# A change to a kernel

A Trainium2 kernel in raw Bass. Each change is traced through the code before it is run; then its result is given, and at the end why.

## The inputs

From the reference program:

~~~python
D_MODEL = 1024
BATCH = 1
SEQ = 256
DEPTH = 1
ATT_Q_HEADS = 8
ATT_KV_HEADS = 2
ATT_HEAD_DIM = 64
WINDOW = 128
ATT_BLOCK = 128
GLA_HEADS = 4
GLA_DK = 64
GLA_DV = 128
GLA_GATE_RANK = 16
GLA_GATE_NORMALIZER = 16.0
GLA_CHUNK = 64
N_EXPERTS = 32
TOP_K = 4
D_EXPERT = 1024
SWIGLU_LIMIT = 7.0
SWIGLU_ALPHA = 1.702
MOE_BLOCK = 128
NORM_EPS = 1e-6
ATT_WIDTH = ATT_Q_HEADS * ATT_HEAD_DIM
ATT_KV_WIDTH = ATT_KV_HEADS * ATT_HEAD_DIM
GLA_K_WIDTH = GLA_HEADS * GLA_DK
GLA_V_WIDTH = GLA_HEADS * GLA_DV
MIX_WIDTH = ATT_WIDTH + GLA_V_WIDTH
IN_SPLITS = (ATT_WIDTH, ATT_KV_WIDTH, ATT_KV_WIDTH, GLA_K_WIDTH, GLA_K_WIDTH, GLA_V_WIDTH, GLA_V_WIDTH, GLA_GATE_RANK)
IN_WIDTH = 2 * ATT_WIDTH + 2 * ATT_KV_WIDTH + 2 * GLA_K_WIDTH + 2 * GLA_V_WIDTH + GLA_GATE_RANK - ATT_WIDTH
HEAD_DIM = 64
NSA_HEADS = 4
NSA_W = NSA_HEADS * HEAD_DIM
NSA_CMP_LEN = 32
NSA_CMP_STRIDE = 16
NSA_CMP_HIDDEN = 256
NSA_SEL_BLOCK = 64
NSA_TOPN = 16
NSA_WINDOW = 512
MOBA_HEADS = 4
BIG = 1e9
def setup_inputs(seed=0):
    out = dict(first_inputs(seed))
    for name, value in second_inputs(seed + 1).items():
        if name != "x":
            out[name + "_2"] = value
    for name, value in third_inputs(seed + 2).items():
        if name != "x":
            out[name + "_3"] = value
    return out
def setup_inputs(seed=0):
    import zlib
    import numpy as np
    out = dict(_drawn_inputs(seed))
    spreads = {}
    factors = {'g_post_mix': 2.821,
     'g_post_ffn': 5.619,
     'sinks': 3.042,
     'b_mlp1': 4.62,
     'b_mlp2': 5.574,
     'c_3': 8.0,
     'w_ada_3': 8.0,
     'b_ada_3': 8.0,
     'norm1_3': 8.0,
     'norm2_3': 8.0,
     'w_in_3': 8.0,
     'w_ret_o_3': 8.0,
     'q_norm_3': 8.0,
     'kv_norm_3': 8.0,
     'w_uq_3': 8.0,
     'w_ukv_3': 8.0,
     'w_mla_o_3': 8.0,
     'w_out_3': 8.0,
     'w_grp_3': 8.0,
     'b_grp_3': 64.0,
     'w_exp_3': 8.0,
     'b_exp_3': 64.0,
     'w1_3': 8.0,
     'w3_3': 8.0,
     'w2_3': 8.0,
     'final_norm_3': 7.933}
    for name, (base, spread) in spreads.items():
        noise = np.random.default_rng([zlib.crc32(name.encode()), seed]).standard_normal(out[name].shape)
        drawn = base * np.exp(spread * noise) if base else spread * noise
        out[name] = __import__('jax').numpy.asarray(drawn.astype(out[name].dtype))
    for name, factor in factors.items():
        out[name] = (out[name] * factor).astype(out[name].dtype)
    return out
~~~

## The kernel

This version passes the check below. Parts that the changes do not touch are left out, as marked.

~~~python
from contextlib import ExitStack
import numpy as np
import concourse.bass as bass
from concourse import mybir
F32 = mybir.dt.float32
ALU = mybir.AluOpType
ACT = mybir.ActivationFunctionType
AX = mybir.AxisListType
P = 128
S = 256
NT = S // P
D = 1024
KT = D // P
# ... lines 14 to 22 left out
BANK = 512
# ... lines 24 to 26 left out
C1 = 32
STRIPS1 = 4
PASSES = E1 + TOP1 * S // C1
# ... lines 30 to 84 left out
    same = np.arange(P)[:, None] // BLK == np.arange(P // BLK)[None, :]
# ... lines 86 to 107 left out
    at, out = [0] * SLOTS, []
# ... lines 109 to 113 left out
def build(nc, I, out, rel_scratch):
    first, end, first_slab, release = product_plan()
    landed = landed_plan()
    with ExitStack() as ctx:
# ... lines 118 to 124 left out
        HTY = sb("HTY", [P, SLAB])
        HT = HTY[:, 0:KT * S].rearrange("p (k s) -> p k s", k=KT)
        Y = HTY[:, KT * S:].rearrange("p (a d) -> p a d", a=NT)
# ... lines 128 to 139 left out
        diag, same = sb("diag", [P, P]), sb("same", [P, P // BLK])
# ... lines 141 to 151 left out
        ps = ctx.enter_context(nc.psum_tensor("ps", [P, 8, BANK], F32))
# ... lines 153 to 158 left out
        def carve(base, *shape):
            n = int(np.prod(shape))
            assert base + n <= 13312, (base, shape)
            return shaped(scr[:, base:base + n], shape)
        b_router, b_route3 = rows[:, 0:32], rows[:, 32:68]
        qn_row, kvn_row = rows[:, 128:512], rows[:, 512:768]
        gla_norm, sinks = rows[:, 768:896], rows[:, 896:904]
        conv_g, conv_b, hgrn_g = rows[:, 1024:1280], rows[:, 1280:1536], rows[:, 1536:1792]
        iota = rows[:, 1792:1792 + NIOTA]
        cvec = shaped(cols[:, 0:16], (2, KT))
        b_gate = cols[:, 16:18]
        conv_bias = cols[:, 18:20]
        tab = cols[0:33, 24:32]
        cmp_pe = shaped(cols[:, 32:64], (2, 16))
        csil = shaped(cols[:, 64:80], (2, KT))
        var, std, rstd = stat[:, 64:80], stat[:, 80:96], stat[:, 96:112]
        moment = stat[:, 0:64]
        bnst = stat[:, 128:140]
        att_stat = [{n: stat[:, 144 + 32 * b + 4 * i:148 + 32 * b + 4 * i]
                     for i, n in enumerate(("max", "shift", "sum", "inv", "sink"))} for b in range(2)]
        relv = Y[0:8, 1, 0:BANK]
        onehot = Y[0:33, 1, BANK:2 * BANK]
        slab_landed = [sem(f"slab_landed{i}") for i in range(SLOTS)]
        product_ready, product_free = sem("product_ready"), sem("product_free")
        consts_landed, first_landed = sem("consts_landed"), sem("first_landed")
        vec_landed = [sem(f"vec_landed{i}") for i in range(GVSLOTS)]
        vec_used = sem("vec_used")
        zeros_ready = sem("zeros_ready")
        rel_stored, rel_landed = sem("rel_stored"), sem("rel_landed")
        moe1_params_landed = sem("moe1_params_landed")
        block2_params_landed, tables_landed = sem("block2_params"), sem("tables")
        x_landed, stored = sem("x_landed"), sem("stored")
        dve_step, act_step = sem("dve_step"), sem("act_step")
        var_ready, std_ready = sem("var_ready"), sem("std_ready")
        cond_ready, h1_ready, loglog_ready = (sem(n) for n in ("cond_ready", "h1_ready", "loglog_ready"))
        mix_ready, h2_ready, route_shift, route_exp, gates_ready = (sem(n) for n in (
            "mix_ready", "h2_ready", "route_shift", "route_exp", "gates_ready"))
        m1 = {n: sem("m1_" + n) for n in (
            "counted", "listed", "masked", "pick", "pick_back", "gather", "slots_read", "turn_tokens", "gather_read", "back", "back_read",
            "up", "up_read", "glu", "sig", "hidden", "turn", "turn_read", "gates_turned", "gates_read", "down_begun", "down", "down_read",
            "scatter", "sum", "sum_read", "step")}
        m1_slab_used = [sem(f"m1_slab_used{j}") for j in range(3)]
        m1_landed = [sem(f"m1_landed{i}") for i in range(6)]
        m1_row_landed = sem("m1_row_landed")
        m3 = {n: sem("m3_" + n) for n in (
            "counted", "listed", "masked", "pick", "pick_back", "gather", "gather_read", "up", "sil", "hidden", "turn",
            "turn_read", "down", "down_read", "back", "back_read", "sum", "sum_read", "step")}
        m3_landed = [sem(f"m3_landed{i}") for i in range(6)]
        x1_ready, blocks_ready, conv_gated, conv_ready, convln_ready, keep_ready, log_ready = (sem(n) for n in (
            "x1_ready", "blocks_ready", "conv_gated", "conv_ready", "convln_ready", "keep_ready", "log_ready"))
        y2_ready, relu_ready, x2_ready, u1_ready, cq_ready, rope_ready = (sem(n) for n in (
            "y2_ready", "relu_ready", "x2_ready", "u1_ready", "cq_ready", "rope_ready"))
        ret_scores, ret_decayed, ret_out, ret_copied, ret_ready, mlarope_ready = (sem(n) for n in (
            "ret_scores", "ret_decayed", "ret_out", "ret_copied", "ret_ready", "mlarope_ready"))
        ret_gated, merge_ready, u2_ready, final_ready, mla_ready, convsilu_ready = (sem(n) for n in (
            "ret_gated", "merge_ready", "u2_ready", "final_ready", "mla_ready", "convsilu_ready"))
        att = {n: sem("att_" + n) for n in (
            "scores", "scores_read", "shift", "probs", "turned", "turned_copied", "out", "out_read", "sink")}
        lin = {n: sem("lin_" + n) for n in (
            "cum", "qdiff", "qexp", "queries", "kexp", "keys", "keys_used", "ddiff", "dexp", "sub", "diag", "diag_used", "tiles",
            "merged", "out", "read")}
        sS, sP, sPT = carve(6400, 4, S), carve(7424, 4, S), carve(8448, 2, 4, P)
        BIASR, BIASCR, flip = carve(6400, 8, S), carve(8448, NT, 4, NCMP), carve(8704, P)
        ada_bias = [scr[0:6 * D // P, col:col + P] for col in (6144, 5120)]
        ada_quarters = carve(6272, P), carve(5248, P)
        Q1, AV = carve(0, 4, S), carve(1024, NT, P)
        GQ, GK = carve(1280, 2, S), carve(1792, 2, S)
        GVV, GG = carve(2304, NT, BANK), carve(3328, NT, BANK)
        GA, GZ, GL, CUM = carve(4352, S), carve(4608, 2, S), carve(5120, 2, S), carve(5632, 2, S)
        b1row = scr[:, 0:BANK]
# ... lines 229 to 235 stand in the diff
        rcur, gcur = carve(5760, NT), carve(5762, NT)
        EPASS, ESTEPS, EMORE = carve(5764, E1), carve(5796, S // C1), carve(3392, E1, S // C1)
        OFFSET1, START1, PASSED1 = carve(3648, PASSES + 2), carve(3714, PASSES + 2), carve(7084, PASSES + 2, E1)
        WORK = carve(3780, END1)
        gatesT = scr[0:E1, 5804:6060]
        b2row = scr[0:E1, 6060:7084]
        m1_slabs = [shaped(ring[:, j, :], (2, 2 * F1)) for j in range(3)] + [
            MOD[:, 1:5, :].rearrange("p (k m) d -> p k (m d)", k=2), shaped(HTY[:, :], (4, D)), carve(9216, 4, D)]
        GLA_KD = carve(10496, 2, 2, S)
        LQ = carve(6400, 2, NBLK, BLK)
        GLA_AT = carve(12032, 4, S), carve(4608, 4, P)
        GLA_LD, HG_LD = carve(10496, 2, PART, S), carve(5376, 2, PART, S)
        flat_h = H.rearrange("p a d -> p (a d)")
        QS, LQS = shaped(flat_h[:, 0:768], (2, 3, 2, NBLK * PART)), shaped(flat_h[:, 768:1152], (2, 3, NBLK, PART))
        OFFS = shaped(flat_h[:, 1152:1280], (4, P // BLK, PART))
        KS = shaped(HTY[:, 0:1536], (3, 2, S))
        Q2, QM = carve(0, 2, S), carve(512, 2, S)
        VS, VW, VM = carve(1024, NT, 64), carve(1152, NT, 64), carve(1280, NT, S)
        GN = carve(1792, NT, 12)
        KCT, BLOCKS, CHID = carve(1824, 2, S), carve(2336, 2, 16, NCMP), carve(2816, 2, 2, NCMP)
        VC = carve(2880, 64)
        CMID = carve(12032, 2, P)
        cmp_b1 = [scr[32 * (kv + 1):32 * (kv + 1) + 1, 13056:13312] for kv in range(2)]
        cw2, pww = carve(12288, 2, 2, 64), carve(12544, 2, S)
        convrow = scr[0:CONVW, 13056:13312]
        convw = carve(2944, 2, 32)
        CA, CG, CACC = carve(3520, 2, CONVW - 1 + S), carve(4096, 2, S), carve(4608, 2, S)
        CTOK, CSIL = carve(3520, NT, S), carve(4608, 2, S)
        QH, FH, IH, GH = carve(9472, 2, S), carve(9984, 2, S), carve(10496, NT, S), carve(11008, NT, S)
        HCUM, HLOG = carve(11520, 2, S), carve(4096, 2, S)
        ONSA = carve(12032, 4, 64)
        HG_KD, LQ2 = carve(0, 2, 2, S), carve(1024, 2, NBLK, BLK)
        HG_AT = carve(1824, 4, S), carve(3520, 4, P)
        FFT = carve(0, 32, S)
        RQ, RK = carve(0, 8, S), carve(2048, 8, S)
        RV, RG = carve(4096, NT, D), carve(6144, NT, D)
        RTMP = carve(8192, 2, 4, S)
        RT = carve(8192, 4, 2, S)
        CQ, CKV, KPE = carve(10240, NT, 384), carve(11008, NT, S), carve(11520, 2, S)
        CQT, CKVT = carve(12032, 3, S), carve(12800, 2, S)
        MG1, MG2 = carve(0, NT, D), MOD[:, 0:2, :]
        QNT, QPE, KNT, VV = carve(0, 8, S), carve(2048, 2, 4, S), carve(4096, 8, S), carve(9472, NT, D)
        YM = carve(0, NT, D)
        LR, LE = carve(0, NT, 36), carve(72, NT, 36)
        GE, MASK3 = carve(144, NT, E3), carve(208, NT, E3)
        LOGITS3, CHOSEN3 = carve(272, NT, 49), carve(370, NT, 49)
        INGROUP, BEST3 = carve(468, NT, 38), carve(544, NT, 38)
        TOPG, TOPE = carve(620, NT, 8), carve(636, NT, 8)
        GSEL, GPEN = carve(652, NT, G3), carve(660, NT, G3)
        MASKED3 = carve(668, 3 * E3)
        EPLACE3 = carve(764, NT, E3)
        QCOUNT, QSTEPS, QMORE = carve(828, QUADS), carve(836, S // C3), carve(844, QUADS, S // C3)
        PASSED, START3 = carve(908, PASSES3 + 2, QUADS), carve(1116, PASSES3 + 2)
        OFFSET3, WORK3 = carve(1142, PASSES3 + 2), carve(1168, WORK_COLUMNS - COUNT3)
        rcur3, gcur3 = carve(1203, NT, JOBS), carve(1211, NT, JOBS)
        PICK3, PICKG3 = carve(1280, NT, SLOTS3), carve(1536, NT, SLOTS3)
        PT3 = carve(1792, S)
        XG3, hT3 = carve(5120, KT, SLOTS3), carve(6144, 2, SLOTS3)
        sil3, aS3 = carve(6400, F3), carve(6656, F3)
        YS3 = carve(6912, D)
        m3_slabs = [shaped(v.rearrange("p k n -> p (k n)"), (2, KT, F3)) for v in m1_slabs[0:4]] + [
            shaped(v.rearrange("p k n -> p (k n)"), (4, D)) for v in m1_slabs[4:]]
        units = []
        def unit(kind, tile, group, nk, width):
            units.append((kind, tile, group, nk, width))
        for t in range(NT):
            for grp in range(2):
                unit("window", t, grp, P * (t + 1), 64)
        for t in range(NT):
# ... lines 305 to 344 left out
        def _(sp):
# ... lines 346 to 371 left out
            def expert_slab(e, j):
                sp.dma_start(m1_slabs[j], I["w_mlp1"][0][e][2 * P * j:2 * P * (j + 1), :].rearrange("(p k) n -> p k n", p=P)).then_inc(m1_landed[j], 16)
# ... lines 374 to 407 left out
            for half in range(2):
                load(s, slot(s, KT, 64, 2560)[:, :, 32 * half:32 * half + 32],
                     kpn(w3[:, 4736 + 32 * (1 - half):4768 + 32 * (1 - half)]))
            column_slabs(w3, [4800, 5312, 5824, 6336, 6848])
            column_slabs(I["w_ret_o_3"][0], [0, 512, 1024])
            for grp in range(2):
# ... lines 414 to 416 left out
                for half in range(2):
                    dst = shaped(ring[:, s % SLOTS, 2304:3072], (3, 4, 64))[:, :, :, 32 * half:32 * half + 32]
                    c = P + 32 * (1 - half)
# ... lines 420 to 458 left out
        def _(pool):
# ... lines 460 to 516 left out
            def expert_slab(e, j):
                pool.dma_start(m1_slabs[j].rearrange("p (t k) n -> p t k n", t=2),
# ... lines 519 to 523 left out
            pool.dma_start(b2row, I["b_mlp2"][0]).then_inc(moe1_params_landed, 16)
# ... lines 525 to 550 left out
        def _(pe):
# ... lines 552 to 565 left out
            def turn(src, ready=None):
                for a in range(NT):
                    if ready is not None:
                        pe.wait_ge(ready, a + 1)
                    for half in range(2):
                        b = bank()
                        for k in range(4):
                            mm = pe.transpose(b[:, P * k:P * (k + 1)], src[:, a, P * (4 * half + k):P * (4 * half + k + 1)],
# ... lines 574 to 585 left out
            def features(cols_of, rhs=HT, nk=KT, m=P):
                b = bank()
                for i, c in enumerate(cols_of):
                    if isinstance(c, tuple):
                        for k in range(nk):
                            for half in range(2):
                                mm = pe.matmul(b[64 * half:64 * half + 64, S * i:S * (i + 1)], c[half](k), rhs[:, k, :],
# ... lines 593 to 719 left out
                    for h in range(4):
                        for kt in range(a + 1):
                            w = AT[0][:, h, P * a:P * (a + 1)] if kt == 0 else AT[1][:, h, :]
                            mm = pe.matmul(ps[:, 4 + a, h * dv:(h + 1) * dv], w, v[:, kt, h * dv:(h + 1) * dv],
                                           start=kt == 0, stop=kt == a)
                mm.then_inc(lin["out"], 1)
            pe.wait_ge(first_landed, 16 * n_first)
            pe.wait_ge(cond_ready, 1)
            for i in range(4):
                modulation("ada1a", 0, i)
            pe.wait_ge(consts_landed, 16 * n_consts)
            pe.wait_ge(zeros_ready, 5)
            b = bank()
            close(pe.matmul(b[0:8, :], tab, onehot, start=True, stop=True))
            turn(H, h1_ready)
            pe.wait_ge(product_free, end["h1T"])
            s = first_slab["in1"]
            weights(s)
            w = slot(s, KT, BANK)
            features([col(w, 0), col(w, P)])
            features([col(w, 2 * P), col(w, 3 * P)])
            weights(s + 1)
            w = slot(s + 1, KT, BANK)
            features([twice(w, 0), twice(w, 64)])
            tokens(lambda k: w[:, k, P:2 * P], P)
            features([col(w, S), col(w, S + P)])
            weights(s + 2)
            w2 = slot(s + 2, KT, BANK)
            features([col(w2, 0), col(w2, P)])
            tokens(lambda k: w2[:, k, S:2 * S], S)
            weights(s + 3)
            w3 = slot(s + 3, KT, BANK)
            tokens(lambda k: w3[:, k, 0:S], S)
            tokens(lambda k: w3[:, k, S:2 * S], S)
            weights(s + 4)
            w4 = slot(s + 4, KT, 272)
            tokens(lambda k: w4[:, k, 0:S], S)
            features([col(w4, S, 16)], m=16)
            b = bank()
            pe.wait_ge(product_free, end["in1"])
            for c in range(2):
                mm = pe.matmul(b[:, S * c:S * (c + 1)], wgu[:, P * c:P * (c + 1)], GA[0:16, :], start=True, stop=True)
            close(mm)
            pe.wait_ge(rel_landed, 16 * (1 + 4 * NT))
            for i in range(4):
                b = bank()
                close(pe.matmul(b, flip, BIASR[:, 2 * i:2 * i + 2, :], start=True, stop=True))
            b = bank()
            close(pe.matmul(b[:, 0:NT * 4 * NCMP], flip, BIASCR, start=True, stop=True))
            def rest_of_modulation(i):
                for x in range(2):
                    modulation("ada1b", 0, 4 + 2 * i + x)
            attention(0, n_window, rest_of_modulation)
            linear_attention(0, GLA_KD, GLA_LD, GLA_AT, GVV, P)
            pe.wait_ge(mix_ready, 1)
            turn(Y)
            pe.wait_ge(product_free, end["mix1T"])
            wide_by_tile("out1")
            turn(H, h2_ready)
            pe.wait_ge(product_free, end["h2T"])
            tokens(lambda k: wr1[:, k, :], E1)
            pe.wait_ge(m1["masked"], 1)
            b = bank()
            for a in range(NT):
                pe.matmul(b[:, E1 * a:E1 * (a + 1)], tri[:, :], MASK[:, a, :], start=True, stop=a == 0)
                if a == 1:
                    pe.matmul(b[:, E1:2 * E1], ones[:, 0:P], MASK[:, 0, :], start=False, stop=True)
            for a in range(NT):
                mm = pe.matmul(b[:, 2 * E1:3 * E1], ones[:, 0:P], MASK[:, a, :], start=a == 0, stop=a == 1)
# ... lines 789 to 794 stand in the diff
                    mm = pe.transpose(ps[0:E1, 7, P * a:P * (a + 1)], GT[:, a, :], ident[:, :])
# ... lines 796 to 805 stand in the diff
                    pe.wait_ge(m1["gather_read"], n)
                for a in range(NT):
                    for q in range(STRIPS1):
                        mm = pe.matmul(ps[C1 * q:C1 * (q + 1), 3, 0:S], PICK[:, a, :], H[:, a, S * q:S * (q + 1)],
                                       start=a == 0, stop=a == NT - 1)
                mm.then_inc(m1["gather"], 1)
            def turn_tokens(n):
                pe.wait_ge(m1["slots_read"], n + 1)
                for i in range(2):
                    mm = pe.transpose(ps[:, 3, P * i:P * (i + 1)], XS[:, i:S:2], ident[:, :])
                mm.then_inc(m1["turn_tokens"], 1)
            def back(n):
                pe.wait_ge(m1["pick_back"], n + 1)
                for a in range(NT):
                    mm = pe.transpose(ps[:, 2, S + P * a:S + P * (a + 1)], PICKG[:, a, :, :].rearrange("p t c -> p (t c)"),
                                      ident[:, :])
                mm.then_inc(m1["back"], 1)
            def up(n, b, e):
                if b == 0 and not (isinstance(n, int) and n == 0):
                    pe.wait_ge(m1["up_read"], n)
                for j in (2 * b, 2 * b + 1):
                    if j == 3:
                        pe.wait_ge(m1_row_landed, 16 * e + 16)
                    pe.wait_ge(m1_landed[j], 16 * e + 16)
                    for i in range(2):
                        for c in range(STRIPS1):
                            mm = pe.matmul(ps[C1 * c:C1 * (c + 1), 0, :], XG[:, 2 * j + i, :],
                                           m1_slabs[j][:, i, BANK * c:BANK * (c + 1)], start=j + i == 0, stop=False)
                    if j < 3:
                        mm.then_inc(m1_slab_used[j], 1)
                if b == 1:
                    for c in range(STRIPS1):
                        mm = pe.matmul(ps[C1 * c:C1 * (c + 1), 0, :], ones[32 * c:32 * c + 1, 0:C1], b1row[32 * c:32 * c + 1, :],
                                       start=False, stop=True)
                    mm.then_inc(m1["up"], 1)
            def turn_hidden(n):
                pe.wait_ge(m1["hidden"], n + 1)
                pe.wait_ge(m1["back_read"], n + 1)
                for i in range(2):
                    mm = pe.transpose(ps[:, 2, P * i:P * (i + 1)], aS[:, i:S:2], ident[:, :])
                mm.then_inc(m1["turn"], 1)
            def down(n, e):
# ... lines 848 to 869 stand in the diff
            def expert_pass(n, e, e_before):
                pe.wait_ge(m1["gather_read"], n + 1)
                up(n, 0, e)
                turn_hidden(n - 1)
                gather(n + 1)
                down(n - 1, e_before)
                turn_tokens(n + 1)
                up(n, 1, e)
                scatter(n - 1)
                back(n)
            pe.sem_inc(m1["scatter"], 1)
            pe.wait_ge(product_free, end["rank1"])
            gather(0)
            turn_tokens(0)
            pe.wait_ge(m1["gather_read"], 1)
            up(0, 0, 0)
            up(0, 1, 0)
            start_sums()
            gather(1)
            turn_tokens(1)
            back(0)
            pe.wait_ge(m1["listed"], 1)
            n_passes = pe.value_load(work[0:1, 0:1], min_val=E1, max_val=PASSES)
            with pe.Fori(1, n_passes) as n:
                expert_pass(n, expert_of(n), expert_of(n - 1))
            turn_hidden(n_passes - 1)
            down(n_passes - 1, expert_of(n_passes - 1))
            scatter(n_passes - 1, last=True)
            pe.wait_ge(x1_ready, 1)
            pe.wait_ge(block2_params_landed, 96)
            turn(X)
            b = bank()
            for c in range(2):
                mm = pe.transpose(b[:, 32 * c:32 * c + CONVW], convrow[:, P * c:P * (c + 1)], ident[0:CONVW, 0:CONVW])
            close(mm)
            pe.wait_ge(product_free, end["x1T"])
            s = first_slab["in2"]
            weights(s)
            w = slot(s, KT, BANK)
            features([col(w, 0), col(w, P)])
            features([twice(w, 256), twice(w, 320)])
            features([twice(w, 384)])
            tokens(lambda k: w[:, k, 448:512], 64)
            weights(s + 1)
            w1 = slot(s + 1, KT, 396)
            features([twice(w1, 0)])
            tokens(lambda k: w1[:, k, 64:140], 76)
            features([col(w1, 140), col(w1, 268)])
            for i in range(4):
                weights(s + 2 + i)
                wi = slot(s + 2 + i, KT, BANK)
                if i < 3:
                    features([col(wi, 0), col(wi, P)])
                if i in (1, 2):
                    features([col(wi, S), col(wi, S + P)])
                if i == 3:
                    tokens(lambda k: wi[:, k, 0:S], S)
                if i in (0, 3):
                    tokens(lambda k: wi[:, k, S:2 * S], S)
            pe.wait_ge(blocks_ready, 1)
            for kv in range(2):
                s = first_slab["cmp2"] + kv
                weights(s)
                w = slot(s, 16, S)
                b = bank()
                for k in range(16):
                    for c in range(2):
                        pe.matmul(b[64 * c:64 * c + NCMP, 0:P], BLOCKS[:, kv, k, :], w[:, k, P * c:P * (c + 1)], start=k == 0, stop=False)
                r = 32 * (kv + 1)
# ... lines 939 to 949 left out
            for half in range(2):
                mm = mm_k(b[64 * half:64 * half + 64, 0:NCMP], lambda k: cw2[:, 0, k, :], lambda k: CHID[:, 0, k, :], 2)
# ... lines 952 to 974 left out
            turn(Y)
# ... lines 976 to 1030 left out
            turn(Y)
# ... lines 1032 to 1059 left out
            for half in range(2):
                tokens(lambda k: w[:, k, 4 * half:4 * half + 4, P:], BANK, lhs=CKVT, nk=2)
# ... lines 1062 to 1065 left out
            turn(Y)
# ... lines 1067 to 1075 left out
            for a in range(NT):
                for half in range(2):
                    pe.matmul(sum_bank(a, half), ones[0:1, 0:P], BD[0:1, 0:2, 1, :], start=True, stop=False, skip_group_check=True)
# ... lines 1079 to 1087 left out
            def gather(n):
                pe.wait_ge(m3["pick"], n + 1)
                if not (isinstance(n, int) and n <= 1):
                    pe.wait_ge(m3["down_read"], n - 1)
                for half in range(2):
                    for k in range(4):
                        mm = mm_k(ps[:, 2 + half, P * k:P * (k + 1)], lambda a: H[:, a, 4 * half + k:D:KT],
# ... lines 1095 to 1105 left out
            def scatter(n, last=False):
                pe.wait_ge(m3["back_read"], n + 1)
                pe.wait_ge(m3["down_read"], n + 1)
                for a in range(NT):
                    for half in range(2):
                        mm = pe.matmul(sum_bank(a, half), PT3[:, P * a:P * (a + 1)], YS3[:, BANK * half:BANK * (half + 1)],
                                       start=False, stop=last, skip_group_check=True)
                if last:
# ... lines 1114 to 1125 left out
            def down(n, q):
# ... lines 1127 to 1129 left out
                for half in range(2):
                    for c in range(2):
                        for t in range(JOBS):
                            mm = pe.matmul(ps[32 * t:32 * (t + 1), 2 + half, :], hT3[:, c, C3 * t:C3 * (t + 1)],
                                           m3_slabs[4 + t // 2][:, 2 * (t % 2) + c, BANK * half:BANK * (half + 1)],
# ... lines 1135 to 1150 left out
            scatter(n_passes - 1, last=True)
        @block.scalar
        def _(act):
# ... lines 1154 to 1165 left out
            def read(dst, src, func=ACT.Copy, **kw):
# ... lines 1167 to 1173 left out
            def turned():
                for a in range(NT):
                    for half in range(2):
                        b = product()
                        read(HT[:, 4 * half:4 * half + 4, P * a:P * (a + 1)], b.rearrange("p (k n) -> p k n", k=4))
            def wide(dst, func=ACT.Copy):
# ... lines 1180 to 1190 left out
            def diagonal(b, first_slot, n):
                v = b[:, 0:S * n].rearrange("p (c n) -> p c n", c=n)
                act.activation(BD[0:64, first_slot:first_slot + n, 0, :], v[0:64], ACT.Copy)
# ... lines 1194 to 1197 left out
            def attention(u0, u1, between=lambda i: None):
                for u in range(u0, u1):
# ... lines 1200 to 1216 left out
                    act.activation(sPT[0:n, 0:kts, :, :].rearrange("p k h q -> p k (h q)"), ps[0:n, 6:6 + kts, :], ACT.Copy)\
# ... lines 1218 to 1228 left out
            def linear_attention(n, cum, KDb, dst, dv):
# ... lines 1230 to 1238 left out
                for a in range(NT):
                    act.activation(dst[:, a, :], ps[:, 4 + a, 0:4 * dv], ACT.Copy).then_inc(lin["read"], 1)
            def log_sigmoid_part(dst, src):
                step(act.activation(dst, src, ACT.Abs))
                step(act.activation(dst, dst, ACT.Exp, scale=-1.0))
                act.activation(dst, dst, ACT.Ln, bias=1.0).then_inc(loglog_ready, 1)
            act.wait_ge(first_landed, 16 * n_first)
            act.activation(csil[:, :, :], cvec[:, :, :], ACT.Silu).then_inc(cond_ready, 1)
            root(2)
            for i in range(4):
                modulation(0, i)
            act.wait_ge(consts_landed, 16 * n_consts)
            b = product()
            read(relv, b[0:8, :])
            act.wait_ge(product_free, end["rel"])
            act.dma_start(rel_scratch, relv).then_inc(rel_stored, 16)
            turned()
            for i in range(2):
                b = product()
                read(Q1[:, 2 * i:2 * i + 2, :], two(b))
            diagonal(product(), 0, 2)
            read(AV[:, :, :], two(product(), P))
            read(GQ[:, :, :], two(product()), scale=0.125)
            read(GK[:, :, :], two(product()))
            for i in range(2):
                read(GVV[:, :, S * i:S * (i + 1)], two(product()))
            for i in range(2):
                read(GG[:, :, S * i:S * (i + 1)], two(product()), ACT.Silu)
            read(GA[0:16, :], product()[0:16, 0:S])
            b = product()
            act.activation(GZ[:, 0, :], b[:, 0:S], ACT.Identity, bias=b_gate[:, 0:1])
            read(GZ[:, 1, :], b[:, S:2 * S], ACT.Identity, bias=b_gate[:, 1:2])
            act.wait_ge(product_free, end["gate1"])
            log_sigmoid_part(GL[:, :, :], GZ[:, :, :])
            for i in range(4):
                read(BIAS[:, 2 * i:2 * i + 2, :], two(product()))
            read(BIASC[:, :, :, :].rearrange("p t h n -> p (t h n)"), product()[:, 0:NT * 4 * NCMP])
            def rest_of_modulation(i):
                modulation(0, 4 + 2 * i)
                modulation(0, 5 + 2 * i)
                if i == 1:
                    within_blocks(0, GLA_LD)
            attention(0, n_window, rest_of_modulation)
            queries_decay(0, LQ[:, :, :, :])
            linear_attention(0, CUM, GLA_KD, Y[:, :, BANK:], P)
            root(8)
            turned()
            wide_by_tile(H, 2)
            turned()
            read(LOGITS1[:, :, 4:], two(product(), E1))
            act.wait_ge(route_shift, 1)
            act.activation(LX[:, :, :], LX[:, :, :], ACT.Exp).then_inc(route_exp, 1)
            read(MASKED[:, :], product()[:, 0:3 * E1])
            def slots(n):
                act.wait_ge(m1["gather"], n + 1)
                act.activation(XS, ps[:, 3, 0:S], ACT.Copy).then_inc(m1["slots_read"], 1)
            def gathered(n):
                if not (isinstance(n, int) and n == 0):
                    act.wait_ge(m1["up"], n)
                act.wait_ge(m1["turn_tokens"], n + 1)
                act.activation(XG.rearrange("p (q i) c -> p i q c", i=2), ps[:, 3, 0:S].rearrange("p (i q c) -> p i q c", i=2, q=STRIPS1),
                               ACT.Copy).then_inc(m1["gather_read"], 1)
            def way_back(n):
                act.wait_ge(m1["back"], n + 1)
                act.activation(GPT, ps[:, 2, S:2 * S], ACT.Copy).then_inc(m1["back_read"], 1)
            def gate(n):
                act.wait_ge(m1["glu"], n + 1)
                act.activation(sig, glu, ACT.Sigmoid, scale=1.702).then_inc(m1["sig"], 1)
            def turned_hidden(n):
                act.wait_ge(m1["turn"], n + 1)
                act.activation(aT, two(ps[:, 2, :], P), ACT.Copy).then_inc(m1["turn_read"], 1)
# ... lines 1310 to 1316 stand in the diff
                outputs(n - 1)
                gathered(n + 1)
                gate(n)
                way_back(n)
            slots(0)
            gathered(0)
            gate(0)
            act.wait_ge(m1["gates_turned"], 1)
            act.activation(gatesT, ps[0:E1, 7, 0:S], ACT.Copy).then_inc(m1["gates_read"], 1)
            slots(1)
            gathered(1)
            way_back(0)
            act.wait_ge(m1["listed"], 1)
            n_passes = act.value_load(work[0:1, 0:1], min_val=E1, max_val=PASSES)
            with act.Fori(1, n_passes) as n:
                expert_pass(n)
            turned_hidden(n_passes - 1)
# ... lines 1334 to 1340 stand in the diff
            read(convw[:, :, 0:CONVW], two(product(), 32)[:, :, 0:CONVW])
            read(Q2[:, :, :], two(product()))
            read(KCT[:, :, :], two(product()))
            diagonal(product(), 0, 1)
            read(VS[:, :, :], two(product(), 64))
            diagonal(product(), 1, 1)
            b = two(product(), 76)
            act.activation(GN[:, :, :], b[:, :, 64:76], ACT.Sigmoid)
            read(VW[:, :, :], b[:, :, 0:64])
            read(QM[:, :, :], two(product()))
            diagonal(product(), 2, 2)
            read(VM[:, :, :], two(product()))
            read(CA[:, :, CONVW - 1:], two(product()))
            read(CG[:, :, :], two(product()), ACT.Sigmoid)
            read(QH[:, :, :], two(product()))
            read(FH[:, :, :], two(product()))
            read(IH[:, :, :], two(product()))
            read(GH[:, :, :], two(product()), ACT.Sigmoid)
            act.wait_ge(conv_gated, 1)
            act.wait_ge(product_free, end["in2"])
            log_sigmoid_part(HLOG[:, :, :], FH[:, :, :])
            act.wait_ge(log_ready, 1)
            act.activation(FH[:, :, :], FH[:, :, :], ACT.Sigmoid, scale=-1.0).then_inc(keep_ready, 1)
            for kv in range(2):
                b = product()
                act.activation(CMID[0:NCMP, kv, :], b[0:NCMP, 0:P], ACT.Gelu_apprx_tanh)
                read(CMID[64:64 + NCMP, kv, :], b[64:64 + NCMP, 0:P], ACT.Gelu_apprx_tanh)
            read(CHID[:, :, :, :], product()[:, 0:2 * P].rearrange("p (a c n) -> p a c n", a=2, c=2)[:, :, :, 0:NCMP])
            b = product()
            act.activation(KC[0:64, 0, :], b[0:64, 0:NCMP], ACT.Copy)
            read(KC[64:P, 1, :], b[64:P, 0:NCMP])
            read(VC[0:NCMP, :], product()[0:NCMP, 0:64])
            attention(n_window, n_window + n_nsa, lambda i: modulation(1, i))
            for i in range(n_nsa, 12):
                modulation(1, i)
                if i == 10:
                    within_blocks(1, HG_LD)
                    queries_decay(1, LQ2[:, :, :, :])
            read(CTOK[:, :, :], two(product()))
            root(2)
            act.wait_ge(convln_ready, 1)
            act.activation(CTOK[:, :, :], CTOK[:, :, :], ACT.Silu).then_inc(convsilu_ready, 1)
            read(CSIL[:, :, :], two(product()))
            read(Y[:, :, 512:768], two(product()))
            linear_attention(1, HCUM, HG_KD, Y[:, :, 768:], 64)
            root(8)
            turned()
            wide_by_tile(H, 1)
            turned()
            for i in range(16):
                read(FFT[:, 2 * i:2 * i + 2, :], two(product()), ACT.Relu)
            for i in range(8):
                read(H[:, :, P * i:P * (i + 1)], two(product(), P))
            for a in range(NT):
                root(1)
                root(1)
            turned()
            for i in range(4):
                read(RQ[:, 2 * i:2 * i + 2, :], two(product()))
            for i in range(4):
                read(RK[:, 2 * i:2 * i + 2, :], two(product()))
            wide(RV)
            wide(RG, ACT.Silu)
            for a in range(NT):
                read(CQ[:, a, :], product()[:, 0:384])
            read(CKV[:, :, :], two(product()))
            read(KPE[:, :, :], two(product()))
            root(4)
            for h in range(4):
                act.wait_ge(ret_out, h + 1)
                act.activation(Y[:, :, S * h:S * (h + 1)], two(ps[:, 6 + h % 2, :]), ACT.Copy).then_inc(ret_copied, 1)
# ... lines 1412 to 1438 left out
            def gathered(n):
                for half in range(2):
                    act.wait_ge(m3["gather"], 2 * n + half + 1)
                    act.activation(XG3[:, 4 * half:4 * half + 4, :], ps[:, 2 + half, :].rearrange("p (k c) -> p k c", k=4),
                                   ACT.Copy).then_inc(m3["gather_read"], 1)
# ... lines 1444 to 1446 left out
            def turned_hidden(n):
                act.wait_ge(m3["turn"], n + 1)
                act.activation(hT3[:, :, :], two(ps[:, 1, :], P), ACT.Copy).then_inc(m3["turn_read"], 1)
            def way_back(n):
                act.wait_ge(m3["back"], n + 1)
                act.activation(PT3, ps[:, 1, S:2 * S], ACT.Copy).then_inc(m3["back_read"], 1)
            def outputs(n):
                act.wait_ge(m3["down"], n + 1)
                act.activation(YS3.rearrange("p (c n) -> p c n", c=2), ps[:, 2:4, :], ACT.Copy).then_inc(m3["down_read"], 1)
# ... lines 1456 to 1468 left out
            for a in range(NT):
                act.activation(Y[:, a, :].rearrange("p (c n) -> p c n", c=2), ps[:, 4 + 2 * a:6 + 2 * a, :], ACT.Copy)\
# ... lines 1471 to 1473 left out
        def _(dve):
# ... lines 1475 to 1580 left out
            def finish(u):
# ... lines 1582 to 1595 left out
                dst = Y[:, t, at:at + 4 * width].rearrange("p (h d) -> p h d", h=4)
# ... lines 1597 to 1608 left out
            def within_blocks(n, q, k, cum, LDb):
# ... lines 1610 to 1633 left out
                def weigh_parts_before():
                    step(dve.memset(QS, 0.0))
                    dve.wait_ge(lin["dexp"], n + 1)
                    for h in range(2):
                        for pair in range(2):
                            rows_ = slice(64 * h, 64 * h + 64)
# ... lines 1640 to 1660 left out
            def linear_attention(n, q, k, LQb, KDb, AT):
# ... lines 1662 to 1667 left out
                for h in range(2):
                    for pair in range(2):
                        rows_ = slice(64 * h, 64 * h + 64)
# ... lines 1671 to 1727 left out
            o = Y[:, :, BANK:]
# ... lines 1729 to 1749 left out
            def picked(n):
                shape = [P, NT, C1]
                tell(dve.tensor_tensor(PICK[:, :, :], both(iota[:, 0:C1]), rcur.unsqueeze(2).to_broadcast(shape), ALU.is_equal),
# ... lines 1753 to 1757 left out
            def pick_back(n):
                shape = [P, NT, STRIPS1, C1]
# ... lines 1760 to 1770 left out
            shape = [P, E1, S // C1]
            step(dve.tensor_scalar(ESTEPS, iota[:, 0:S // C1], float(C1), None, ALU.mult))
# ... lines 1773 to 1792 left out
            def activation(n, astep):
                dve.wait_ge(m1["up"], n + 1)
                tell(dve.tensor_scalar(glu, ps[:, 0, 0:BANK:2], 7.0, None, ALU.min), m1["glu"], n + 1)
                tell(dve.tensor_scalar(lin1, ps[:, 0, 1:BANK:2], 7.0, -7.0, ALU.min, ALU.max), m1["up_read"], n + 1)
                dve.wait_ge(m1["sig"], n + 1)
                astep(dve.tensor_tensor(sig, sig, glu, ALU.mult))
                tell(dve.scalar_tensor_tensor(aS, lin1, 1.0, sig, ALU.add, ALU.mult), m1["hidden"], n + 1)
# ... lines 1800 to 1802 left out
            step(dve.tensor_scalar(OFFSET1, OFFSET1, float(C1), None, ALU.mult))
# ... lines 1804 to 1824 left out
            add_gated_norm(Y, 5, m1["sum_read"], NT)
# ... lines 1826 to 1829 left out
            for kv in range(2):
                for r in range(2):
                    for jh in range(2):
                        hs = slice(64 * r, 64 * r + 64)
# ... lines 1834 to 1873 left out
            o = Y[:, :, 768:]
# ... lines 1875 to 1903 left out
            for h in range(2):
                hs = slice(64 * h, 64 * h + 64)
# ... lines 1906 to 1922 left out
            for a in range(NT):
                for h in range(4):
                    moments(Y[:, a, S * h:S * (h + 1)], 4 * a + h)
            inverse_roots(8, 1e-6)
            for a in range(NT):
                for h in range(4):
                    yh = Y[:, a, S * h:S * (h + 1)]
                    center_scale(yh, yh, 4 * a + h)
            tell(dve.tensor_tensor(Y[:, :, :], Y[:, :, :], RG[:, :, :], ALU.mult), ret_ready, 1)
# ... lines 1932 to 2047 left out
            add_gated(Y, 5)
# ... lines 2049 to 2073 left out
~~~

## The check

Each version is built for the chip and then run in the instruction-level simulator with its race detector on. The run must end, and the outputs must be finite and agree with the reference within bounds. A version can fail by a data race, a semaphore race, a deadlock, NaN or inf, wrong values, a read of memory that it has not written, or a refusal by the build. The simulator fills memory that was never written with NaN and refuses most reads of bytes that still belong to an earlier tile.

## Change 1, to the kernel above

~~~diff
--- before.py
+++ after.py
@@ -229,7 +229,7 @@
         XG, XS, GPT = carve(512, KT, C1), carve(768, S), carve(1024, S)
         PICK, PICKG = carve(1280, NT, C1), carve(1344, NT, STRIPS1, C1)
         glu, lin1, sig, aS = carve(1600, S), carve(1856, S), carve(2112, S), carve(2368, S)
-        aT, YS = carve(2624, 2, P), carve(2880, BANK)
+        aT, YS = carve(2624, 2, P), carve(2880, S)
         GT, EPLACE, MASK = carve(5248, NT, E1), carve(5312, NT, E1), carve(5376, NT, E1)
         MASKED, LX = carve(5440, 3 * E1), carve(5536, NT, E1)
         LOGITS1, CHOSEN1, TOPL = carve(5600, NT, 4 + E1), carve(5672, NT, 4 + E1), carve(5744, NT, 8)
@@ -789,6 +789,8 @@
             close(mm)
             def sum_bank(a, half):
                 return ps[:, 4 + 2 * a + half, :]
+            def sum_quarter(a, q):
+                return ps[:, 4 + q, S * a:S * (a + 1)]
             def start_sums():
                 pe.wait_ge(gates_ready, 1)
                 for a in range(NT):
@@ -796,10 +798,10 @@
                 mm.then_inc(m1["gates_turned"], 1)
                 pe.wait_ge(m1["gates_read"], 1)
                 pe.wait_ge(moe1_params_landed, 16)
-                for a in range(NT):
-                    for half in range(2):
-                        pe.matmul(sum_bank(a, half), gatesT[:, P * a:P * (a + 1)], b2row[:, BANK * half:BANK * (half + 1)],
-                                  start=True, stop=False, skip_group_check=True)
+                for q in range(STRIPS1):
+                    for a in range(NT):
+                        pe.matmul(sum_quarter(a, q), gatesT[:, P * a:P * (a + 1)], b2row[:, S * q:S * (q + 1)],
+                                  start=a == 0, stop=False, skip_group_check=True)
             def gather(n):
                 pe.wait_ge(m1["pick"], n + 1)
                 if not (isinstance(n, int) and n == 0):
@@ -848,22 +850,20 @@
                 pe.wait_ge(m1["turn_read"], n + 1)
                 for j in (4, 5):
                     pe.wait_ge(m1_landed[j], 16 * e + 16)
-                    for i in range(2):
-                        for t in range(2):
-                            c = 2 * (j - 4) + t
-                            for half in range(2):
-                                r = 2 * C1 * half + C1 * t
-                                mm = pe.matmul(ps[r:r + C1, 1, :], aT[:, i, C1 * c:C1 * (c + 1)],
-                                               m1_slabs[j][:, 2 * t + i, BANK * half:BANK * (half + 1)],
-                                               start=j + i == 4, stop=j + i == 6)
+                    for t in range(2):
+                        c = 2 * (j - 4) + t
+                        for i in range(2):
+                            for q in range(STRIPS1):
+                                mm = pe.matmul(ps[C1 * q:C1 * (q + 1), 1, 0:S], aT[:, i, C1 * c:C1 * (c + 1)],
+                                               m1_slabs[j][:, 2 * t + i, S * q:S * (q + 1)],
+                                               start=c + i == 0, stop=c + i == 4)
                     mm.then_inc(m1["down_begun" if j == 4 else "down"], 1)
             def scatter(n, last=False):
                 pe.wait_ge(m1["down_read"], n + 1)
                 for a in range(NT):
-                    for half in range(2):
-                        r = slice(2 * C1 * half, 2 * C1 * (half + 1))
-                        mm = pe.matmul(sum_bank(a, half), GPT[r, P * a:P * (a + 1)], YS[r, :], start=False, stop=last,
-                                       skip_group_check=True)
+                    for q in range(STRIPS1):
+                        r = slice(C1 * q, C1 * (q + 1))
+                        mm = pe.matmul(sum_quarter(a, q), GPT[r, P * a:P * (a + 1)], YS[r, :], start=False, stop=last, skip_group_check=True)
                 mm.then_inc(m1["sum" if last else "scatter"], 1)
             def expert_of(n):
                 return pe.value_load(work[0:1, bass.ds(n + OF_PASS, 1)], min_val=0, max_val=E1 - 1)
@@ -1310,7 +1310,7 @@
             def outputs(n):
                 act.wait_ge(m1["scatter"], n + 1)
                 act.wait_ge(m1["down"], n + 1)
-                act.activation(YS, ps[:, 1, :], ACT.Copy).then_inc(m1["down_read"], 1)
+                act.activation(YS, ps[:, 1, 0:S], ACT.Copy).then_inc(m1["down_read"], 1)
             def expert_pass(n):
                 turned_hidden(n - 1)
                 slots(n + 1)
@@ -1334,7 +1334,7 @@
             outputs(n_passes - 1)
             act.wait_ge(m1["sum"], 1)
             for a in range(NT):
-                act.activation(Y[:, a, :].rearrange("p (c n) -> p c n", c=2), ps[:, 4 + 2 * a:6 + 2 * a, :], ACT.Copy)\
+                act.activation(Y[:, a, :].rearrange("p (q n) -> p q n", q=STRIPS1), ps[:, 4:8, S * a:S * (a + 1)], ACT.Copy)\
                     .then_inc(m1["sum_read"], 1)
             root(2)
             turned()
~~~

### Trace

1. Hunks in diff order.
 - YS shrinks from `carve(2880, BANK)` to `carve(2880, S)`, now scr columns 2880 to 3136.
 - `sum_quarter(a, q)` is added: bank 4+q, columns 256a to 256a+256.
 - `start_sums` makes 8 matmuls of 256 columns in place of 4 of 512, with `start=a == 0`.
 - `down` makes 32 matmuls into `ps[32q:32q+32, 1, 0:256]`, flags from c+i. The `down_begun` and `down` increments remain.
 - `scatter` makes 8 matmuls with K=32, rows 32q of GPT and YS, into `sum_quarter`.
 - ACT's `outputs` reads `ps[:, 1, 0:S]`.
 - The final copy to Y reads `ps[:, 4:8, 256a:256a+256]`.

2. YS bytes. Nothing in the printed carves starts between 2880 and 3136 in this phase; the next is `EMORE` at 3392, and aT ends at 2624+256=2880. The single printed write is [P,256] from [P,256], so the shapes agree. The scatter reads `YS[r, :]`, also 256 wide. Any use of YS in left-out lines is not visible. A shrink frees bytes and adds no overlap.

3. `start_sums` operands. `gatesT[:, P*a:P*(a+1)]` is [32,128]. `b2row[:, 256q:256q+256]` ends at 1024, the width of b2row (7084-6060). The output is [128,256]. Both operands start at partition 0, in SBUF. The old `gates_read` and `moe1_params_landed` waits still precede them.

4. Do two writes in one bank spoil each other's written bits? Bank 4, q=0: a=0 has start, which clears bits over the whole 2 KiB bank on all four quadrants (the output has 128 partitions), then sets columns 0:256. Next a=1 has no start; columns 256:512 have clear bits, so it overwrites and sets them. The Trainium skill's PSUM page gives exactly this as the sound idiom for two groups on disjoint columns of a bank. With start on both, a=1 would have cleared a=0's bits; `start=a == 0` avoids that. The loop order, q outside and a inside, puts a=0 first in every bank. Bank 7 also held the transposed gates in columns 0:256, read by ACT before `gates_read`; the start at q=3, a=0 overwrites them only after that wait. Stale data in columns 256:512 of bank 7 is overwritten as well.

5. `down` arithmetic. After `up`, strip c of bank 0 holds hidden features 256c to 256c+255; `aS[:, i:S:2]` turned gives at partition p, column 32c+token the feature 256c+2p+i. `aT[:, i, 32c:32c+32]` is that block [128,32]. The weight is `m1_slabs[j][:, 2*t+i, ...]` with c=2(j-4)+t, the same c and i pairing as the removed lines used. For each q, eight matmuls cover c=0..3, i=0..1: 8×128=1024 features. Formerly t=0 and t=1 lay in different strips and the scatter added them; now one strip holds the whole sum for its 256 output columns.

6. `down` flags. c+i for j=4: t=0 gives 0,1; t=1 gives 1,2. For j=5: 2,3 then 3,4. So start occurs only at (c,i)=(0,0) and stop only at (3,1), once for each q. Could start at q=1 clear q=0's bits? The clear covers the quadrants written, and the output of q covers only quadrant q. All four quadrants therefore remain independent. `up` interleaves four strips in bank 0 in the same form. Columns 256:512 of bank 1 are not written and, by the changed `outputs`, not read.

7. Slab release. The increment sits after the t loop, on the last matmul of j=4 (t=1, i=1, q=3). Matmuls complete in program order, so `down_begun` means all reads of slab 4 are done, and `down` all of slab 5. The `m1_landed[j]` waits stand ahead of each j. The loading engines' waits are left out, but the increment counts remain one each per pass.

8. Reuse of bank 1 and YS. PE pass n=1: `down(0)`, then `scatter(0)` waits `down_read` ≥ 1. Pass 2: `down(1)` follows `scatter(0)`, hence follows ACT's read of bank 1. ACT `outputs(0)` waits `scatter` ≥ 1, met by the initial `sem_inc`; `outputs(1)` waits ≥ 2, met by `scatter(0)`. The increment is on the last of eight matmuls (a=1, q=3), and earlier ones complete no later. A middle pass shifts the numbers by one; the final `scatter(n_passes-1, last=True)` raises `sum` instead. No semaphore value changes.

9. `scatter` content. Is strip q of GPT a copy for the same tokens? `back` transposes PICKG "p (t c)", giving partition 32t+c. The removed scatter used rows 0:64 for half 0 and 64:128 for half 1, each with two token copies, so correct results there required all four strips to hold the same gates. The body of `pick_back` is partly left out, but its shape [P, NT, STRIPS1, C1] fits. The new K=32 contraction uses strip q once with the complete sum, so no term is doubled or lost.

10. Row tiles. K=32 at partitions 0, 32, 64 and 96 puts matmuls in four row tiles that may run at once, and the skill's PSUM page warns that different row tiles of one tiling mode writing one bank × quadrant collide. Trip a=0: row tile 0 to bank 4, 1 to bank 5, 2 to bank 6, 3 to bank 7. Trip a=1: the same pairing with columns 256:512. No bank gets two row tiles within a scatter, nor between passes. With the old `sum_bank(a, half)` layout, quarters 0 and 1 would have shared a bank.

11. What of `start_sums`, which writes all four banks from row tile 0? The first scatter(0) waits for `down_read` ≥ 1, which ACT raises after `down(0)` completed; PE issued `down(0)` after `start_sums`, and matmuls complete in order. Bank 7's first scatter is thus ordered behind it. Operand starts of 96 are legal for these slices of 32 partitions, and K=1 matmuls already use `ones[96:97]`.

12. The final copy. Y viewed "p (q n)" with q=4 is [P,4,256]; the source is [P,4,256], banks 4..7 at columns 256a. Quarter q lands in Y columns 256q, matching the slab columns `S*q`. Each copy touches all four banks, but both follow `sum` ≥ 1, and PE's next write waits `x1_ready`. The DVE lines that raise it are left out; `turn(X)` reads both tiles under that one wait, and `add_gated_norm` takes `m1["sum_read"]` with NT, so both reads appear to precede it. `sum_read` still rises twice.

13. Block 3. It still calls `sum_bank`, which remains defined, with its own `start=True`; m3's gather, back and down define their own outputs. Nothing there depends on the block 1 layout of banks 4 to 7.

14. Weighing. The riskiest new access is the K=32 scatter from four row tiles together with two column groups per sum bank. It is closed by `ps[:, 4 + q, S * a:S * (a + 1)]`, which gives each row tile its own bank, and by `start=a == 0`. Products, flags, shapes and semaphore counts all close on printed lines; the residual risk is in left-out uses of YS or the old layout. The forecast is a pass.

Verdict before the run: it passes the check (chance of passing: 91 in 100).

### Result

The version passed the check. It also gave the right result on a Trainium2 chip.

## Why change 1 passed

A near version failed with a data race:

~~~text
PsumBankConflict: PSUM bank conflict (core 0): PE WRITE(ps) and the earlier PE WRITE(ps) both use PSUM bank 4, partitions 0-31, and nothing orders them: the earlier instruction is PE instruction #1062 and engine PE is only synchronized with PE instructions through #1039. PSUM collision: two Tensor Engine matmuls from different row tiles (stationary operands at SBUF partitions 0 and 32, tiling mode 32x128) write the same PSUM bank quadrant (partitions 0-127 and 0-127) without ordering. The PE array runs different row tiles of one tiling mode concurrently; on trn2 this is NRT error 1004 (PSUM_COLLISION) at 4 or more fp32 columns per matmul and silently wrong sums at 1-2 columns.
[cut]
~~~

From that version to this one:

~~~diff
--- before.py
+++ after.py
@@ -790,4 +790,6 @@
             def sum_bank(a, half):
                 return ps[:, 4 + 2 * a + half, :]
+            def sum_quarter(a, q):
+                return ps[:, 4 + q, S * a:S * (a + 1)]
             def start_sums():
                 pe.wait_ge(gates_ready, 1)
@@ -797,8 +799,8 @@
                 pe.wait_ge(m1["gates_read"], 1)
                 pe.wait_ge(moe1_params_landed, 16)
-                for a in range(NT):
-                    for half in range(2):
-                        pe.matmul(sum_bank(a, half), gatesT[:, P * a:P * (a + 1)], b2row[:, BANK * half:BANK * (half + 1)],
-                                  start=True, stop=False, skip_group_check=True)
+                for q in range(STRIPS1):
+                    for a in range(NT):
+                        pe.matmul(sum_quarter(a, q), gatesT[:, P * a:P * (a + 1)], b2row[:, S * q:S * (q + 1)],
+                                  start=a == 0, stop=False, skip_group_check=True)
             def gather(n):
                 pe.wait_ge(m1["pick"], n + 1)
@@ -862,6 +864,5 @@
                     for q in range(STRIPS1):
                         r = slice(C1 * q, C1 * (q + 1))
-                        mm = pe.matmul(sum_bank(a, q // 2)[:, S * (q % 2):S * (q % 2 + 1)], GPT[r, P * a:P * (a + 1)], YS[r, :],
-                                       start=False, stop=last, skip_group_check=True)
+                        mm = pe.matmul(sum_quarter(a, q), GPT[r, P * a:P * (a + 1)], YS[r, :], start=False, stop=last, skip_group_check=True)
                 mm.then_inc(m1["sum" if last else "scatter"], 1)
             def expert_of(n):
@@ -1334,5 +1335,5 @@
             act.wait_ge(m1["sum"], 1)
             for a in range(NT):
-                act.activation(Y[:, a, :].rearrange("p (c n) -> p c n", c=2), ps[:, 4 + 2 * a:6 + 2 * a, :], ACT.Copy)\
+                act.activation(Y[:, a, :].rearrange("p (q n) -> p q n", q=STRIPS1), ps[:, 4:8, S * a:S * (a + 1)], ACT.Copy)\
                     .then_inc(m1["sum_read"], 1)
             root(2)
~~~

The risk is the narrower contraction in `scatter`. `GPT[r, ...]` and `YS[r, :]` now span 32 partitions starting at 0, 32, 64 and 96, so four row tiles of one tiling mode run concurrently. The PSUM page of the Trainium skill and the message both state the deciding rule: different row tiles of one tiling mode must not write one bank × quadrant without ordering.

`return ps[:, 4 + q, S * a:S * (a + 1)]` gives row tile q its own bank 4+q. The two values of `a` share that bank, but they come from the same row tile.

The near version wrote `sum_bank(a, q // 2)[:, S * (q % 2):S * (q % 2 + 1)]`. For a=0, q=0 and q=1 both go to bank 4, from start partitions 0 and 32, the bank and partitions the message names. Those two matmuls are the likely pair, since no wait stands between them.

The new layout also puts two column groups in each sum bank. `start=a == 0` in `start_sums` clears the bits once per bank, and a=1 then overwrites clear columns. `start_sums` writes all four banks from row tile 0, but `pe.wait_ge(m1["down_read"], n + 1)` separates it from the first scatter. The final copy reads `ps[:, 4:8, S * a:S * (a + 1)]`, matching the layout.

The trace in hindsight. The forecast was right. Step 10 decided it: it paired each row tile with its bank and stated that under `sum_bank` quarters 0 and 1 would share a bank, which is what the near version's run reported. Steps 4 and 11 closed the related risks of the written bits and of `start_sums` against the first scatter. 

Step 9 rested partly on the left-out body of `pick_back`, and step 12 on the left-out lines that raise `x1_ready`. Step 2 left open any unseen use of YS, and step 14 any unseen use of the old layout. The simulator pass found no fault from these, and the chip result was right as well.

To carry over. When a matmul's contraction is split into 32-partition strips, list for each start partition the PSUM bank and quadrant it writes, and check that no two row tiles of one tiling mode share one without a wait or an explicit drain between them. If the new layout then puts several column groups that are open at once in one bank and quadrant, check that only the first matmul there has start.
